# A change to a kernel

A Trainium2 kernel in Tile for eight cores. Each change is traced through the code before it is run; then its result is given, and at the end why.

## The inputs

From the reference program:

~~~python
D_MODEL = 1024
BATCH = 1
SEQ = 1024
DEPTH = 2
GRID_W = 64
HEAD_DIM = D_MODEL // 16
GROUP_W = 4 * HEAD_DIM
MIX_WIDTH = 4 * GROUP_W
N_HEADS_A = 4
N_KV_A = 2
GQA_GROUP = N_HEADS_A // N_KV_A
N_HEADS_B = 4
MLA_Q_RANK = 3 * HEAD_DIM
MLA_KV_RANK = 2 * HEAD_DIM
MLA_NOPE = HEAD_DIM
MLA_ROPE = HEAD_DIM // 2
MLA_V = HEAD_DIM
N_HEADS_C = 4
DIFF_QK = HEAD_DIM // 2
DIFF_V = HEAD_DIM
N_HEADS_D = 4
NA_ROWS_MAX = 8
NA_COLS = 16
D_FF = 4 * D_MODEL
Q_BLOCK = 128
ROPE_BASE = 10000.0
EPS = 1e-6
A_COLS = (N_HEADS_A + 2 * N_KV_A) * HEAD_DIM
B_COLS = MLA_Q_RANK + MLA_KV_RANK + MLA_ROPE
C_COLS = 3 * GROUP_W
D_COLS = 3 * GROUP_W
IN_COLS = A_COLS + B_COLS + C_COLS + D_COLS
SPLITS = (A_COLS, A_COLS + B_COLS, A_COLS + B_COLS + C_COLS)
kernel_name = 'hybrid_parallel_heads_encoder'
_drawn_inputs = setup_float32
def setup_float32(seed: int = 0) -> dict:
    key = jax.random.key(0)
    ks = jax.random.split(key, 26)
    L = DEPTH
    def dense(k, fan_in, fan_out):
        return jax.random.normal(k, (L, fan_in, fan_out), jnp.float32) * fan_in ** -0.5
    def gain(k, dim):
        return 1.0 + 0.02 * jax.random.normal(k, (L, dim), jnp.float32)
    def small(k, shape, sc):
        return sc * jax.random.normal(k, shape, jnp.float32)
    return {
        'x': jax.random.normal(ks[0], (BATCH, SEQ, D_MODEL), jnp.float32),
        'norm_mix_pre': gain(ks[1], D_MODEL),
        'norm_mix_post': gain(ks[2], D_MODEL),
        'norm_mlp_pre': gain(ks[3], D_MODEL),
        'norm_mlp_post': gain(ks[4], D_MODEL),
        'w_in': dense(ks[5], D_MODEL, IN_COLS),
        'a_q_norm': gain(ks[6], HEAD_DIM),
        'a_k_norm': gain(ks[7], HEAD_DIM),
        'b_cq_norm': gain(ks[8], MLA_Q_RANK),
        'b_ckv_norm': gain(ks[9], MLA_KV_RANK),
        'b_w_uq': dense(ks[10], MLA_Q_RANK, N_HEADS_B * (MLA_NOPE + MLA_ROPE)),
        'b_w_ukv': dense(ks[11], MLA_KV_RANK, N_HEADS_B * (MLA_NOPE + MLA_V)),
        'c_lambda_q1': small(ks[12], (L, DIFF_QK), 0.1),
        'c_lambda_k1': small(ks[13], (L, DIFF_QK), 0.1),
        'c_lambda_q2': small(ks[14], (L, DIFF_QK), 0.1),
        'c_lambda_k2': small(ks[15], (L, DIFF_QK), 0.1),
        'd_rel_bias': small(ks[16], (L, N_HEADS_D, 2 * NA_ROWS_MAX - 1, 2 * NA_COLS - 1), 0.1),
        'g_out_a': gain(ks[17], GROUP_W),
        'g_out_b': gain(ks[18], GROUP_W),
        'g_out_c': gain(ks[19], DIFF_V),
        'g_out_d': gain(ks[20], GROUP_W),
        'w_out': dense(ks[21], MIX_WIDTH, D_MODEL),
        'w_up': dense(ks[22], D_MODEL, D_FF),
        'w_down': dense(ks[23], D_FF, D_MODEL),
    }
def setup_float32(seed=0):
    import zlib
    import numpy as np
    out = dict(_drawn_inputs(seed))
    spreads = {}
    factors = {'norm_mix_post': 2.98,
     'norm_mlp_pre': 3.546,
     'norm_mlp_post': 3.646,
     'a_q_norm': 7.639,
     'a_k_norm': 7.103,
     'b_cq_norm': 8.0,
     'b_ckv_norm': 3.879,
     'c_lambda_q2': 3.657,
     'c_lambda_k2': 2.975,
     'g_out_a': 5.992,
     'g_out_b': 6.314,
     'g_out_c': 8.0,
     'g_out_d': 6.119}
    for name, (base, spread) in spreads.items():
        noise = np.random.default_rng([zlib.crc32(name.encode()), seed]).standard_normal(out[name].shape)
        drawn = base * np.exp(spread * noise) if base else spread * noise
        out[name] = __import__('jax').numpy.asarray(drawn.astype(out[name].dtype))
    for name, factor in factors.items():
        out[name] = (out[name] * factor).astype(out[name].dtype)
    return out
def setup_inputs():
    return {k: jnp.asarray(v).astype(jnp.bfloat16) for k, v in setup_float32(0).items()}
~~~

## The kernel

This version passes the check below. Parts that the changes do not touch are left out, as marked.

~~~python
import math
import numpy as np
# ... lines 3 to 8 stand in the diff
AX = mybir.AxisListType.X
BF = dt.bfloat16
HF = dt.float16
F32 = dt.float32
# ... lines 13 to 21 stand in the diff
    inv = 10000.0 ** (-np.arange(0, 32, 2, dtype=np.float32) / 32)
    inv = inv.astype(np.float32)
    def cs(pos):
        a = pos.astype(np.float32)[:, None] * inv[None, :]
        return np.cos(a).astype(np.float32), np.sin(a).astype(np.float32)
    cr, sr = cs(t // 64)
    cc, sc = cs(t % 64)
    ropeA = np.concatenate([cr, cr, cc, cc, -sr, sr, -sc, sc], 1)
# ... lines 30 to 32 left out
    rope = np.concatenate([ropeA, ropeB], 1).astype(np.float32)
# ... lines 34 to 55 left out
    sq = np.concatenate([eye, eye[::-1], bdiag], 1)
# ... lines 57 to 67 left out
    return dict(rope=rope, aq=aq.reshape(32, 512).astype(np.float16), ak=ak.reshape(32, 4096).astype(np.float16),
                sq=sq.astype(np.float16), mask=mask.reshape(1024, 640).astype(b16),
                zero=np.zeros((136, 128), b16))
def kernel(tc, ins, outs):
    nc = tc.nc
    tb = {k: nc.inline_tensor(v, name="tbl_" + k) for k, v in _tables().items()}
    from contextlib import ExitStack
    with ExitStack() as es:
        cp = es.enter_context(tc.tile_pool(name="const", bufs=1))
        wp = es.enter_context(tc.tile_pool(name="wts", bufs=12))
        gp = es.enter_context(tc.tile_pool(name="gat", bufs=1))
        ap_ = es.enter_context(tc.tile_pool(name="act", bufs=1))
        sp = es.enter_context(tc.tile_pool(name="small", bufs=2))
        pp = es.enter_context(tc.tile_pool(name="psum", bufs=1, space=bass.MemoryType.PSUM))
        dp = es.enter_context(tc.tile_pool(name="dram", bufs=1, space=bass.MemoryType.DRAM))
        _body(tc, nc, ins, outs, tb, cp, wp, gp, ap_, sp, pp, dp)
def _body(tc, nc, ins, outs, tb, cp, wp, gp, ap_, sp, pp, dp):
    P = 128
    pid = nc.sync.partition_id()
# ... lines 87 to 102 stand in the diff
    def wdma(out, in_):
        ins_ = nc.sync.dma_start(out=out, in_=in_)
        if len(last) >= 3:
            tc.add_manual_dep(ins_.ins, last[-3].ins.name,
                              mybir.DependencyInfo(mybir.DependencyClass.Sync, mybir.DependencyReason.DATA),
                              reason="throttle")
        last.append(ins_)
    def load_win(l, lo, hi):
        w = hi - lo
        t = wp.tile([P, 8, w], BF, tag="w", name="w_in_c")
        wdma(t[:], ins["w_in"][l].rearrange("(k p) n -> p k n", p=P)[:, :, lo:hi])
        return t
    def load_win_all(l):
        c = {}
        for nm, lo, hi in (("ck", 1120, 1376), ("cv", 1376, 1632), ("bkv", 704, 864), ("akv", 256, 512),
                           ("dk", 1888, 2144), ("dv", 2144, 2400), ("cq", 864, 1120), ("bq", 512, 704),
                           ("aq", 0, 256), ("dq", 1632, 1888)):
            c[nm] = load_win(l, lo, hi)
# ... lines 121 to 160 stand in the diff
    VA = gp.tile([P, 8, 130], HF, name="VA")
    VB = gp.tile([P, 8, 260], HF, name="VB")
    VC = gp.tile([P, 8, 260], HF, name="VC")
    VD = gp.tile([P, 8, 260], HF, name="VD")
    VDw = gp.tile([P, 5, 260], HF, name="VDw")
    nc.gpsimd.memset(KA[64:65], 1.0)
    nc.gpsimd.memset(KB[96:97], 1.0)
    nc.gpsimd.memset(KDw[64:65], 1.0)
    for m in (0, 64):
        nc.gpsimd.memset(KC[m + 32:m + 33], 1.0)
        nc.sync.dma_start(out=KC[m + 33:m + 37].rearrange("p r h f -> p (r h f)"), in_=tb["ak"][bass.ds(pid * 4, 4), :])
    KAo = gp.tile([64, 2, 128], HF, name="KAo")
    KBo = gp.tile([96, 4, 128], HF, name="KBo")
    KCo = gp.tile([P, 4, 128], HF, name="KCo")
    KDo = gp.tile([64, 4, 128], HF, name="KDo")
    VAo = gp.tile([P, 2, 65], HF, name="VAo")
    VBo = gp.tile([P, 4, 65], HF, name="VBo")
    VCo = gp.tile([P, 4, 65], HF, name="VCo")
    VDo = gp.tile([P, 4, 65], HF, name="VDo")
# ... lines 180 to 182 left out
    QA = gp.tile([65, 4, 128], HF, name="QA")
    QB = gp.tile([97, 4, 128], HF, name="QB")
    QC = gp.tile([P, 4, 128], HF, name="QC")
    QD = gp.tile([65, 4, 128], HF, name="QD")
    nc.gpsimd.memset(QC[:], 0.0)
# ... lines 188 to 244 stand in the diff
        transpose8(xn, gain, hT)
        return hT
    def transpose8(src, gain, dst, ks=range(8)):
# ... lines 248 to 263 stand in the diff
                pat = "R p h f -> S p R h f" if len(in_.shape) == 3 else "R p f -> S p R f"
                inc = cc.remote_dma_broadcast_einops(out, in_, remote_sem=s, repeat=pat)
                waits.setdefault(key, []).append((s, inc, out))
            def arrive(key):
                for s, inc, o in waits[key]:
                    cc.wait_inc(s, inc, acquire=[o])
            def projT(w, ncol):
                ps = PS("S", "pT")
                for j in range(ncol // 128):
                    for k in range(8):
                        nc.tensor.matmul(ps[:, 128 * j:128 * j + 128], lhsT=w[:, k, 128 * j:128 * j + 128], rhs=hT[:, k], start=(k == 0), stop=(k == 7))
                return ps
            def proj(w, ncol):
                ps = PS("S", "pj")
# ... lines 278 to 291 left out
            def d_scatter(dst, ps, scale):
                for g in range(2):
                    o = dst[0:64].rearrange("p (j g) f -> p j g f", g=2)[:, :, g]
                    i = ps[64 * g:64 * g + 64, 0:256].rearrange("p (j f) -> p j f", f=128)
                    if g % 2 == 0:
                        nc.scalar.mul(o, i, scale)
                    else:
                        nc.vector.tensor_scalar(o, i, scale, None, AL.mult)
            ps = projT(win["ck"], 256)
            c_scatter(KCo, ps, 1.0)
            bcast("C", KC[0:32], KCo[0:32])
            bcast("C", KC[64:96], KCo[64:96])
            ps = proj(win["cv"], 256)
# ... lines 305 to 326 stand in the diff
                nc.tensor.matmul(pk[0:64, 128 * h:128 * h + 128], lhsT=wukv[:, l, 128 * h:128 * h + 64], rhs=ckvT[:], start=True, stop=True)
            nc.tensor.matmul(pr_[64:96, 0:128], lhsT=krb[:], rhs=ident, start=True, stop=True)
            nc.scalar.copy(KBo[0:64].rearrange("p h f -> p (h f)"), pk[0:64, :])
            nc.vector.tensor_copy(KBo[64:96], pr_[64:96, 0:128].rearrange("p (o f) -> p o f", o=1).to_broadcast([32, 4, 128]))
            bcast("B", KB[0:96], KBo[:])
            pv = PS("T", "pvb")
            nc.tensor.matmul(pv[:, 0:256], lhsT=ckvT[:], rhs=wukv[:, l].rearrange("p (h d) -> p h d", d=128)[:, :, 64:128], start=True, stop=True)
# ... lines 334 to 349 stand in the diff
                xv = xn[:, 0:n].rearrange("p h (a b c) -> p h a b c", a=2, b=2)
                tv = t2[:, 0:n].rearrange("p h (a b c) -> p h a b c", a=2, b=2)
# ... lines 352 to 360 stand in the diff
            ko = a_rope(ps, 2, 1, "k")
            pt = PS("T", "kaT")
            for h in range(2):
                nc.tensor.matmul(pt[0:64, 128 * h:128 * h + 128], lhsT=ko[:, h], rhs=ident, start=True, stop=True)
            nc.scalar.copy(KAo[:].rearrange("p h f -> p (h f)"), pt[0:64, 0:256])
            bcast("A", KA[0:64], KAo[:])
            ps = projT(win["dk"], 256)
            d_scatter(KDo, ps, 1.0)
            bcast("D", KD[:], KDo[:])
            ps = proj(win["dv"], 256)
            vcopy(VDo, ps, 0, 4)
            bcast("D", VD[:], VDo[:].rearrange("p h d -> p (h d)"))
            nc.gpsimd.memset(QC[32:33], 0.0)
            nc.gpsimd.memset(QC[96:97], 0.0)
# ... lines 375 to 399 stand in the diff
            nc.vector.tensor_mul(q2[:, :, 16:32], pqv[:, :, 64:80], bcr(rope[:, 176:192], 16))
            nc.vector.tensor_add(qo[:, :, 64:96], q1[:], q2[:])
            pt = PS("T", "qbT")
            for h in range(4):
                nc.tensor.matmul(pt[0:96, 128 * h:128 * h + 128], lhsT=qo[:, h], rhs=ident, start=True, stop=True)
            nc.scalar.copy(QB[0:96].rearrange("p h f -> p (h f)"), pt[0:96, :])
            ps = proj(win["aq"], 256)
            qa = a_rope(ps, 4, 0, "q")
            pt = PS("T", "qaT")
            for h in range(4):
                nc.tensor.matmul(pt[0:64, 128 * h:128 * h + 128], lhsT=qa[:, h], rhs=ident, start=True, stop=True)
# ... lines 411 to 416 stand in the diff
                wdma(t[:], ins["w_out"][l].rearrange("(k p) n -> p k n", p=P)[:, 2 * i:2 * i + 2])
                W[l]["out"].append(t)
            osb = ap_.tile([P, 1024], HF, tag="osb", bufs=2, name="osb")
            def maxrow(nm, cols, Q, row):
                pt = PS("T", "nmT")
                for i, h in enumerate(cols):
                    nc.tensor.matmul(pt[row:row + 1, 128 * i:128 * i + 128], lhsT=nm[:, h:h + 1], rhs=ident, start=True, stop=True)
# ... lines 424 to 430 stand in the diff
                nc.tensor.matmul(ps[:], lhsT=ident, rhs=bdiag, start=True, stop=True, skip_group_check=True)
                for h in range(4):
                    nc.tensor.matmul(ps[:, 128 * h:128 * h + 128], lhsT=QC[b:b + 37, h], rhs=KCo[b:b + 37, h], start=False, stop=True, skip_group_check=True)
                nc.vector.tensor_reduce(mx[:, 4 * m:4 * m + 4, 0:1], ps[:].rearrange("p (h f) -> p h f", f=128), AX, AL.max)
            arrive("C")
            for h in range(4):
                for c in range(2):
                    pss = []
                    for m in range(2):
                        b = 64 * m
                        ps = PS("S", "sC")
                        nc.tensor.matmul(ps[:], lhsT=QC[b:b + 37, h], rhs=KC[b:b + 37, 4 * c:4 * c + 4, h], start=True, stop=True)
# ... lines 443 to 449 stand in the diff
            pvs = [PS("V", "pvC") for _ in range(2)]
            for kb in range(9):
                for m in range(2):
                    b = 64 * m
                    st = PS("T", "stC")
                    if kb == 0:
                        nc.tensor.matmul(st[:], lhsT=ident, rhs=bdiag, start=True, stop=True, skip_group_check=True)
                    for h in range(4):
                        kt = KCo[b:b + 37, h] if kb == 0 else KC[b:b + 37, kb - 1, h]
                        nc.tensor.matmul(st[:, 128 * h:128 * h + 128], lhsT=kt, rhs=QC[b:b + 37, h], start=(kb > 0), stop=True, skip_group_check=True)
                    PT = ap_.tile([P, 4, 128], HF, tag="PT", bufs=4, name="PT")
                    nc.scalar.activation(PT[:].rearrange("p h f -> p (h f)"), st[:], AF.Exp)
# ... lines 462 to 482 stand in the diff
            nc.vector.tensor_scalar(r[:, 0:4], r[:, 0:4], 1.0 - li, None, AL.mult)
# ... lines 484 to 510 stand in the diff
                for kb in range(8):
                    st = PS("T", "stA")
                    for g in range(0, 4, hk):
                        nc.tensor.matmul(st[:, 128 * g:128 * (g + hk)], lhsT=K[0:kd + 1, kb, g // hk], rhs=Q[0:kd + 1, g:g + hk], start=True, stop=True)
                    PT = ap_.tile([P, 4, 128], HF, tag="PT", bufs=4, name="PT")
                    nc.scalar.activation(PT[:].rearrange("p h f -> p (h f)"), st[:], AF.Exp)
                    for h in range(4):
# ... lines 518 to 542 stand in the diff
                for h in range(4):
# ... lines 544 to 598 stand in the diff
~~~

## The check

Each version is built for the chip and then run in the instruction-level simulator with its race detector on. The run must end, and the outputs must be finite and agree with the reference within bounds. A version can fail by a data race, a semaphore race, a deadlock, NaN or inf, wrong values, a read of memory that it has not written, or a refusal by the build. The simulator fills memory that was never written with NaN and refuses most reads of bytes that still belong to an earlier tile. Tile gives a tile its slot at its first write; tiles of one tag take their slots in the order in which the code first writes them, while other ready work may be reordered; a deadlock over slots is found when the kernel is built.

## Change 1, to the kernel above

~~~diff
--- before.py
+++ after.py
@@ -3,6 +3,7 @@
 import ml_dtypes
 import concourse.bass as bass
 from concourse import mybir
+from concourse.libnrt import PhysicalAddress, get_dma_mask_from_physical, logical_to_physical_core_id
 dt = mybir.dt
 AF = mybir.ActivationFunctionType
 AL = mybir.AluOpType
@@ -13,9 +14,16 @@
 L = 2
 EPS = 1e-6
 NEG = -30000.0
+NARM = 256
+def phys(logical, parity):
+    return logical_to_physical_core_id(logical, parity, trn_type="TRN2")
 ALL8 = [list(range(8))]
 def input_shard_spec():
-    return {"x": (None, ("core_a", "core_b", "hbm"), None)}
+    return {
+        "x": (None, ("core_a", "core_b", "hbm"), None),
+        "w_up": (None, None, ("core_b", "hbm")),
+        "w_down": (None, ("core_b", "hbm"), None),
+    }
 def _tables():
     b16 = ml_dtypes.bfloat16
     t = np.arange(1024)
@@ -87,16 +95,24 @@
     pidg = nc.gpsimd.partition_id()
     sbg = nc.gpsimd.snap((0x33321000 >> (pidg * 4)) & 3, min_val=0, max_val=3)
     zrow = nc.sync.snap(((0x01222234 >> (pid * 4)) & 7) * 2, min_val=0, max_val=8)
+    def SP(shape, dtype, name):
+        big = math.prod(shape[1:]) * (4 if dtype == F32 else 2) >= 768
+        return sp.tile(shape, dtype, name=name, bufs=1 if big else 2)
     PS = lambda tag, name: pp.tile([P, 512], F32, tag=tag, bufs={"S": 3, "T": 3, "V": 2}[tag], name=name)
     x = ap_.tile([P, 1024], F32, name="xres")
     xb = ap_.tile([P, 1024], BF, tag="yt", bufs=2, name="xb")
     nc.sync.dma_start(out=xb[:], in_=ins["x"][0])
     sqt = cp.tile([P, 768], HF, name="sqt")
-    nc.scalar.dma_start(out=sqt[:], in_=tb["sq"][:, :])
+    nc.scalar.dma_start(out=sqt[:, 0:128], in_=tb["sq"][:, 0:128])
     ident, J, bdiag = sqt[:, 0:128], sqt[:, 128:256], sqt[:, 256:768]
-    gcol = cp.tile([P, L, 2, 8], BF, name="gcol")
-    for l in range(L):
-        nc.scalar.dma_start(out=gcol[:, l, 0], in_=ins["norm_mix_pre"][l].rearrange("(k p) -> p k", p=P))
+    R1 = cp.tile([32, 128], BF, name="R1")
+    nc.gpsimd.memset(R1[:], 0.0)
+    nc.scalar.dma_start(out=R1[0:16], in_=ins["norm_mix_pre"].rearrange("l (k p) -> (l k) p", p=P))
+    nc.scalar.dma_start(out=R1[16:18], in_=ins["b_ckv_norm"][:, :])
+    nc.scalar.dma_start(out=R1[18:20], in_=ins["b_cq_norm"][:, 0:128])
+    nc.scalar.dma_start(out=R1[20:22, 0:64], in_=ins["b_cq_norm"][:, 128:192])
+    G1 = cp.tile([P, 32], F32, name="G1")
+    G2 = cp.tile([P, 32], F32, name="G2")
     half = cp.tile([P, 8], F32, name="half")
     nc.vector.memset(half[:], -0.5)
     last = []
@@ -121,40 +137,42 @@
         return c
     W = [dict(), dict()]
     W[0]["in"] = load_win_all(0)
+    def pb(nme, n):
+        a_ = ins[nme][0:1, 0:1]
+        return bass.AP(a_.tensor, a_.offset, [[0, P], [n, L], [1, n]])
+    q = nc.scalar
     rope = cp.tile([P, 256], F32, name="rope")
     nc.sync.dma_start(out=rope[:], in_=tb["rope"][bass.ds(pid * 128, 128), :])
+    wuq = cp.tile([P, L, 2, 384], BF, name="wuq")
+    wukv = cp.tile([P, L, 512], BF, name="wukv")
+    q.dma_start(out=wukv[:], in_=ins["b_w_ukv"].rearrange("l p n -> p l n"))
+    gag = cp.tile([P, L, 2, 64], BF, name="gag")
+    q.dma_start(out=gag[:, :, 1], in_=pb("a_k_norm", 64))
+    q.dma_start(out=gag[:, :, 0], in_=pb("a_q_norm", 64))
+    q.dma_start(out=wuq[:, :, 0], in_=ins["b_w_uq"][:, 0:128, :].rearrange("l p n -> p l n"))
+    q.dma_start(out=wuq[0:64, :, 1], in_=ins["b_w_uq"][:, 128:192, :].rearrange("l p n -> p l n"))
+    q.dma_start(out=sqt[:, 128:768], in_=tb["sq"][:, 128:768])
+    lamv = cp.tile([P, L, 4, 32], BF, name="lamv")
+    for i, nme in enumerate(("c_lambda_q1", "c_lambda_k1", "c_lambda_q2", "c_lambda_k2")):
+        q.dma_start(out=lamv[:, :, i], in_=pb(nme, 32))
     mask = cp.tile([P, 640], BF, name="mask")
     nc.sync.dma_start(out=mask[:], in_=tb["mask"][bass.ds(pid * 128, 128), :])
-    for l in range(L):
-        nc.scalar.dma_start(out=gcol[:, l, 1], in_=ins["norm_mlp_pre"][l].rearrange("(k p) -> p k", p=P))
-    gag = cp.tile([P, L, 2, 64], BF, name="gag")
-    lamv = cp.tile([P, L, 4, 32], BF, name="lamv")
-    gout = cp.tile([P, L, 8], BF, name="gout")
-    gB = cp.tile([P, L, 3], BF, name="gB")
-    wuq = cp.tile([P, L, 2, 384], BF, name="wuq")
-    wukv = cp.tile([P, L, 512], BF, name="wukv")
+    R2 = cp.tile([32, 128], BF, name="R2")
+    nc.gpsimd.memset(R2[:], 0.0)
+    q.dma_start(out=R2[0:16], in_=ins["norm_mlp_pre"].rearrange("l (k p) -> (l k) p", p=P))
+    for i, nme in enumerate(("g_out_a", "g_out_b", "g_out_d")):
+        q.dma_start(out=R2[16 + 4 * i:20 + 4 * i], in_=ins[nme].rearrange("l (k p) -> (l k) p", p=P))
+    for i in range(2):
+        q.dma_start(out=R2[28:30, 64 * i:64 * i + 64], in_=ins["g_out_c"][:, :])
     gpost = cp.tile([P, L, 2, 1024], BF, name="gpost")
-    q = nc.scalar
-    for l in range(L):
-        q.dma_start(out=gag[:, l, 0], in_=ins["a_q_norm"][l:l + 1, :].partition_broadcast(P).rearrange("p a d -> p (a d)"))
-        q.dma_start(out=gag[:, l, 1], in_=ins["a_k_norm"][l:l + 1, :].partition_broadcast(P).rearrange("p a d -> p (a d)"))
-        for i, nme in enumerate(("c_lambda_q1", "c_lambda_k1", "c_lambda_q2", "c_lambda_k2")):
-            q.dma_start(out=lamv[:, l, i], in_=ins[nme][l:l + 1, :].partition_broadcast(P).rearrange("p a d -> p (a d)"))
-        q.dma_start(out=gB[:, l, 0:1], in_=ins["b_cq_norm"][l, 0:128].rearrange("(p o) -> p o", o=1))
-        q.dma_start(out=gB[0:64, l, 1:2], in_=ins["b_cq_norm"][l, 128:192].rearrange("(p o) -> p o", o=1))
-        q.dma_start(out=gB[:, l, 2:3], in_=ins["b_ckv_norm"][l].rearrange("(p o) -> p o", o=1))
-        q.dma_start(out=wuq[:, l, 0], in_=ins["b_w_uq"][l, 0:128, :])
-        q.dma_start(out=wuq[0:64, l, 1], in_=ins["b_w_uq"][l, 128:192, :])
-        q.dma_start(out=wukv[:, l], in_=ins["b_w_ukv"][l])
-        for i, nme in ((0, "g_out_a"), (2, "g_out_b"), (6, "g_out_d")):
-            q.dma_start(out=gout[:, l, i:i + 2], in_=ins[nme][l].rearrange("(k p) -> p k", p=P))
-        for i in (4, 5):
-            for hh in range(2):
-                q.dma_start(out=gout[64 * hh:64 * hh + 64, l, i:i + 1], in_=ins["g_out_c"][l].rearrange("(p o) -> p o", o=1))
-        q.dma_start(out=gpost[:, l, 0], in_=ins["norm_mix_post"][l:l + 1, :].partition_broadcast(P).rearrange("p a d -> p (a d)"))
-        q.dma_start(out=gpost[:, l, 1], in_=ins["norm_mlp_post"][l:l + 1, :].partition_broadcast(P).rearrange("p a d -> p (a d)"))
+    q.dma_start(out=gpost[:, :, 0], in_=pb("norm_mix_post", 1024))
+    q.dma_start(out=gpost[:, :, 1], in_=pb("norm_mlp_post", 1024))
+    hin = [gp.tile([P, 8, 128], HF, name="hin%d" % i) for i in range(3)]
+    pin = [gp.tile([P, 1024], HF, name="pin%d" % i) for i in range(3)]
+    id16 = cp.tile([P, 128], HF, name="id16")
+    nc.scalar.mul(id16[:], ident, 16.0)
     KA = gp.tile([65, 8, 2, 128], HF, name="KA")
-    KB = gp.tile([97, 8, 4, 128], HF, name="KB")
+    KB = gp.tile([P, 8, 4, 128], HF, name="KB")
     KC = gp.tile([P, 8, 4, 128], HF, name="KC")
     KD = gp.tile([64, 8, 4, 128], HF, name="KD")
     KDw = gp.tile([65, 5, 4, 128], HF, name="KDw")
@@ -188,57 +206,65 @@
     for m in (0, 64):
         nc.gpsimd.memset(KCo[m + 32:m + 33], 1.0)
         nc.sync.dma_start(out=QC[m + 33:m + 37].rearrange("p h f -> p (h f)"), in_=tb["aq"][bass.ds(pid * 4, 4), :])
-    Z = dp.tile([L, 4, 34, 128], BF, name="Z")
-    Bq = cp.tile([P, L, 4, 640], BF, name="Bq")
-    for l in range(L):
-        nc.sync.dma_start(out=Z[l].rearrange("h r (a c) -> (h r a) c", c=128), in_=tb["zero"][:, :])
-        nc.sync.dma_start(out=Z[l, :, 2:17, 48:79], in_=ins["d_rel_bias"][l])
+    Z = [dp.tile([4, 34, 128], BF, name="Z%d" % l) for l in range(L)]
+    Bq = [cp.tile([P, 4, 640], BF, name="Bq%d" % l) for l in range(L)]
+    def load_bias(l):
+        nc.sync.dma_start(out=Z[l][:].rearrange("h r (a c) -> (h r a) c", c=128), in_=tb["zero"][:, :])
+        nc.sync.dma_start(out=Z[l][:, 2:17, 48:79], in_=ins["d_rel_bias"][l])
         for h in range(4):
             for b in range(2):
-                base = Z[l, h, bass.ds(zrow + b, 10), 0:64]
+                base = Z[l][h, bass.ds(zrow + b, 10), 0:64]
                 src = bass.AP(base.tensor, base.offset, [[1, 64], [128, 10], [1, 64]])
-                nc.sync.dma_start(out=Bq[64 * b:64 * b + 64, l, h].rearrange("p (t k) -> p t k", k=64), in_=src)
+                nc.sync.dma_start(out=Bq[l][64 * b:64 * b + 64, h].rearrange("p (t k) -> p t k", k=64), in_=src)
     mkb = mask[:].rearrange("p (o n) -> p o n", o=1).to_broadcast([P, 4, 640])
-    for l in range(L):
-        nc.gpsimd.tensor_tensor(Bq[:, l], Bq[:, l], mkb, AL.add)
+    nc.vector.tensor_copy(x[:], xb[:])
     tabA = cp.tile([P, L, 2, 2, 64], F32, name="tabA")
-    for l in range(L):
-        for i in range(2):
+    def make_tabA(l):
+        for i in (1, 0):
             g = gag[:, l, i]
             sc_ = 0.125 if i == 0 else 1.0
-            nc.vector.scalar_tensor_tensor(tabA[:, l, i, 0], rope[:, 0:64], sc_, g, AL.mult, AL.mult)
+            nc.gpsimd.tensor_tensor(tabA[:, l, i, 0], rope[:, 0:64], g, AL.mult)
             gv = g.rearrange("p (a b c) -> p a b c", a=2, b=2)
             rv = rope[:, 64:128].rearrange("p (a b c) -> p a b c", a=2, b=2)
             ov = tabA[:, l, i, 1].rearrange("p (a b c) -> p a b c", a=2, b=2)
             for b in range(2):
-                nc.vector.scalar_tensor_tensor(ov[:, :, b], rv[:, :, b], sc_, gv[:, :, 1 - b], AL.mult, AL.mult)
+                nc.gpsimd.tensor_tensor(ov[:, :, b], rv[:, :, b], gv[:, :, 1 - b], AL.mult)
+            if i == 0:
+                nc.gpsimd.tensor_scalar(tabA[:, l, i], tabA[:, l, i], sc_, None, AL.mult)
     lam = cp.tile([P, L], F32, name="lam")
-    for l in range(L):
-        pr = sp.tile([P, 2, 32], F32, name="pr")
+    def make_lam(l):
+        pr = SP([P, 2, 32], F32, name="pr")
         lv = lamv[:, l].rearrange("p (a b) d -> p a b d", b=2)
         nc.vector.tensor_mul(pr[:], lv[:, :, 0], lv[:, :, 1])
-        s2 = sp.tile([P, 2], F32, name="s2")
+        s2 = SP([P, 2], F32, name="s2")
         nc.vector.reduce_sum(s2[:], pr[:], axis=AX)
-        e2 = sp.tile([P, 2], F32, name="e2")
+        e2 = SP([P, 2], F32, name="e2")
         nc.scalar.activation(e2[:], s2[:], AF.Exp)
         li = 0.8 - 0.6 * math.exp(-0.3 * l)
         nc.vector.scalar_tensor_tensor(lam[:, l:l + 1], e2[:, 0:1], li, e2[:, 1:2], AL.add, AL.subtract)
-    nc.vector.tensor_copy(x[:], xb[:])
+    def cols(R, G):
+        pt = PS("T", "cols")
+        nc.tensor.matmul(pt[:, 0:32], lhsT=R[:], rhs=ident[0:32, 0:32], start=True, stop=True)
+        nc.vector.tensor_copy(G[:], pt[:, 0:32])
+    cols(R1, G1)
+    def gather(l, key):
+        return {"A": G2[:, 16 + 2 * l:18 + 2 * l], "B": G2[:, 20 + 2 * l:22 + 2 * l],
+                "D": G2[:, 24 + 2 * l:26 + 2 * l], "C": G2[:, 28 + l:29 + l]}[key]
     def rstd_of(ss, n, scale):
-        t = sp.tile([P, 8], F32, name="rt")
+        t = SP([P, 8], F32, name="rt")
         nc.vector.tensor_scalar(t[:, 0:n], ss, scale, EPS, AL.mult, AL.add)
-        r = sp.tile([P, 8], F32, name="rr")
+        r = SP([P, 8], F32, name="rr")
         nc.gpsimd.tensor_tensor(r[:, 0:n], t[:, 0:n], half[:, 0:n], AL.pow)
         return r
-    junk = ap_.tile([P, 512], F32, name="junk")
+    junk = ap_.tile([P, 512], BF, name="junk")
     def norm_T(src, gain):
-        ss = sp.tile([P, 2], F32, name="ssx")
+        ss = SP([P, 2], F32, name="ssx")
         for i in range(2):
             nc.scalar.activation(junk[:], src[:, 512 * i:512 * i + 512], AF.Square, accum_out=ss[:, i:i + 1])
-        st = sp.tile([P, 1], F32, name="sst")
+        st = SP([P, 1], F32, name="sst")
         nc.vector.tensor_add(st[:], ss[:, 0:1], ss[:, 1:2])
         r = rstd_of(st[:], 1, 1.0 / 1024)
-        xn = ap_.tile([P, 1024], HF, tag="xn", bufs=2, name="xn")
+        xn = ap_.tile([P, 1024], HF, tag="xn", bufs=1, name="xn")
         hT = ap_.tile([P, 8, 128], HF, tag="hT", bufs=2, name="hT")
         for i in range(2):
             nc.vector.tensor_scalar(xn[:, 512 * i:512 * i + 512], src[:, 512 * i:512 * i + 512], r[:, 0:1], None, AL.mult)
@@ -248,16 +274,17 @@
         ks = list(ks)
         for c in range(0, len(ks), 4):
             kk = ks[c:c + 4]
+            g = gain[:, c:c + len(kk)] if gain.shape[1] > 1 else gain
             ps = PS("T", "tp")
             for i, k in enumerate(kk):
                 nc.tensor.matmul(ps[:, 128 * i:128 * i + 128], lhsT=src[:, 128 * k:128 * k + 128], rhs=ident, start=True, stop=True)
             nc.vector.tensor_tensor(dst[:, kk[0]:kk[0] + len(kk)], ps[:, 0:128 * len(kk)].rearrange("p (k f) -> p k f", f=128),
-                                    gain[:, kk[0]:kk[0] + len(kk)].rearrange("p (k o) -> p k o", o=1).to_broadcast([P, len(kk), 128]), AL.mult)
+                                    g.rearrange("p (k o) -> p k o", o=1).to_broadcast([P, len(kk), 128]), AL.mult)
     for l in range(L):
         with tc.collective(replica_groups=ALL8, shared_outs=[t[:] for t in (KA, KB, KC, KD, VA, VB, VC, VD)], sems=9) as cc:
             sems = list(cc.sems)
             win = W[l]["in"]
-            hT = norm_T(x, gcol[:, l, 0])
+            hT = norm_T(x, G1[:, 8 * l:8 * l + 8])
             waits = {}
             def bcast(key, out, in_):
                 s = sems.pop(0)
@@ -305,22 +332,22 @@
             vcopy(VCo, ps, 0, 4)
             bcast("C", VC[:], VCo[:].rearrange("p h d -> p (h d)"))
             ps = proj(win["bkv"], 160)
-            ss = sp.tile([P, 1], F32, name="ssb")
+            ss = SP([P, 1], F32, name="ssb")
             nc.scalar.activation(junk[:, 0:128], ps[:, 0:128], AF.Square, accum_out=ss[:])
             r = rstd_of(ss[:], 1, 1.0 / 128)
-            ckv = sp.tile([P, 128], HF, name="ckv")
+            ckv = SP([P, 128], HF, name="ckv")
             nc.vector.tensor_scalar(ckv[:], ps[:, 0:128], r[:, 0:1], None, AL.mult)
-            kr = sp.tile([P, 32], F32, name="kr")
-            krs = sp.tile([P, 32], F32, name="krs")
-            krb = sp.tile([P, 32], HF, name="krb")
+            kr = SP([P, 32], F32, name="kr")
+            krs = SP([P, 32], F32, name="krs")
+            krb = SP([P, 32], HF, name="krb")
             nc.vector.tensor_mul(kr[:], ps[:, 128:160], rope[:, 192:224])
             nc.vector.tensor_mul(krs[:, 0:16], ps[:, 144:160], rope[:, 224:240])
             nc.vector.tensor_mul(krs[:, 16:32], ps[:, 128:144], rope[:, 240:256])
             nc.vector.tensor_add(krb[:], kr[:], krs[:])
             pt = PS("T", "ckvT")
             nc.tensor.matmul(pt[:, 0:128], lhsT=ckv[:], rhs=ident, start=True, stop=True)
-            ckvT = sp.tile([P, 128], HF, name="ckvT")
-            nc.vector.tensor_scalar(ckvT[:], pt[:, 0:128], gB[:, l, 2:3], None, AL.mult)
+            ckvT = SP([P, 128], HF, name="ckvT")
+            nc.vector.tensor_scalar(ckvT[:], pt[:, 0:128], G1[:, 16 + l:17 + l], None, AL.mult)
             pk = PS("S", "pk")
             pr_ = PS("T", "pkr")
             for h in range(4):
@@ -334,16 +361,16 @@
             vcopy(VBo, pv, 0, 4)
             bcast("B", VB[:], VBo[:].rearrange("p h d -> p (h d)"))
             def a_rope(ps, n, i, name):
-                sq_ = sp.tile([P, 256], F32, name="asq")
+                sq_ = SP([P, 256], F32, name="asq")
                 nc.scalar.activation(sq_[:, 0:64 * n], ps[:, 0:64 * n], AF.Square)
-                ss = sp.tile([P, 4], F32, name="ass")
+                ss = SP([P, 4], F32, name="ass")
                 nc.vector.reduce_sum(ss[:, 0:n], sq_[:, 0:64 * n].rearrange("p (h d) -> p h d", d=64), axis=AX)
                 r = rstd_of(ss[:, 0:n], n, 1.0 / 64)
-                xn = sp.tile([P, 4, 64], F32, name="axn")
+                xn = SP([P, 4, 64], F32, name="axn")
                 nc.vector.tensor_tensor(xn[:, 0:n], ps[:, 0:64 * n].rearrange("p (h d) -> p h d", d=64),
                                         r[:, 0:n].rearrange("p (h o) -> p h o", o=1).to_broadcast([P, n, 64]), AL.mult)
-                t1 = sp.tile([P, 4, 64], F32, name="at1")
-                t2 = sp.tile([P, 4, 64], F32, name="at2")
+                t1 = SP([P, 4, 64], F32, name="at1")
+                t2 = SP([P, 4, 64], F32, name="at2")
                 bc = lambda t: t.rearrange("p (o d) -> p o d", o=1).to_broadcast([P, n, 64])
                 nc.vector.tensor_mul(t1[:, 0:n], xn[:, 0:n], bc(tabA[:, l, i, 0]))
                 sv = tabA[:, l, i, 1].rearrange("p (a b c) -> p a b c", a=2, b=2)
@@ -352,9 +379,10 @@
                 for b in range(2):
                     nc.gpsimd.tensor_tensor(tv[:, :, :, b], xv[:, :, :, 1 - b],
                                             sv[:, :, b].rearrange("p (o a) c -> p o a c", o=1).to_broadcast([P, n, 2, 16]), AL.mult)
-                o = sp.tile([P, 4, 64], HF, name="aro")
+                o = SP([P, 4, 64], HF, name="aro")
                 nc.vector.tensor_add(o[:, 0:n], t1[:, 0:n], t2[:, 0:n])
                 return o
+            make_tabA(l)
             ps = proj(win["akv"], 256)
             vcopy(VAo, ps, 128, 2)
             bcast("A", VA[:], VAo[:].rearrange("p h d -> p (h d)"))
@@ -375,25 +403,25 @@
             ps = projT(win["cq"], 256)
             c_scatter(QC, ps, 32.0 ** -0.5)
             ps = proj(win["bq"], 192)
-            ss = sp.tile([P, 1], F32, name="ssq")
+            ss = SP([P, 1], F32, name="ssq")
             nc.scalar.activation(junk[:, 0:192], ps[:, 0:192], AF.Square, accum_out=ss[:])
             r = rstd_of(ss[:], 1, 1.0 / 192)
-            cq = sp.tile([P, 192], HF, name="cq")
+            cq = SP([P, 192], HF, name="cq")
             nc.vector.tensor_scalar(cq[:], ps[:, 0:192], r[:, 0:1], None, AL.mult)
             pt = PS("T", "cqT")
             nc.tensor.matmul(pt[:, 0:128], lhsT=cq[:, 0:128], rhs=ident, start=True, stop=True)
             nc.tensor.matmul(pt[0:64, 128:256], lhsT=cq[:, 128:192], rhs=ident, start=True, stop=True)
-            cqT = sp.tile([P, 2, 128], HF, name="cqT")
-            nc.vector.tensor_scalar(cqT[:, 0], pt[:, 0:128], gB[:, l, 0:1], None, AL.mult)
-            nc.vector.tensor_scalar(cqT[0:64, 1], pt[0:64, 128:256], gB[0:64, l, 1:2], None, AL.mult)
+            cqT = SP([P, 2, 128], HF, name="cqT")
+            nc.vector.tensor_scalar(cqT[:, 0], pt[:, 0:128], G1[:, 18 + l:19 + l], None, AL.mult)
+            nc.vector.tensor_scalar(cqT[0:64, 1], pt[0:64, 128:256], G1[0:64, 20 + l:21 + l], None, AL.mult)
             pq = PS("S", "pqb")
             nc.tensor.matmul(pq[:, 0:384], lhsT=cqT[:, 0], rhs=wuq[:, l, 0], start=True, stop=False)
             nc.tensor.matmul(pq[:, 0:384], lhsT=cqT[0:64, 1], rhs=wuq[0:64, l, 1], start=False, stop=True)
-            qo = sp.tile([P, 4, 96], HF, name="qo")
+            qo = SP([P, 4, 96], HF, name="qo")
             pqv = pq[:, 0:384].rearrange("p (h d) -> p h d", d=96)
             nc.scalar.mul(qo[:, :, 0:64], pqv[:, :, 0:64], 96.0 ** -0.5)
-            q1 = sp.tile([P, 4, 32], F32, name="q1")
-            q2 = sp.tile([P, 4, 32], F32, name="q2")
+            q1 = SP([P, 4, 32], F32, name="q1")
+            q2 = SP([P, 4, 32], F32, name="q2")
             bcr = lambda t, n: t.rearrange("p (o d) -> p o d", o=1).to_broadcast([P, 4, n])
             nc.vector.tensor_mul(q1[:], pqv[:, :, 64:96], bcr(rope[:, 128:160], 32))
             nc.vector.tensor_mul(q2[:, :, 0:16], pqv[:, :, 80:96], bcr(rope[:, 160:176], 16))
@@ -411,6 +439,10 @@
             nc.scalar.copy(QA[0:64].rearrange("p h f -> p (h f)"), pt[0:64, :])
             ps = projT(win["dq"], 256)
             d_scatter(QD, ps, 0.125)
+            make_lam(l)
+            load_bias(l)
+            if l == 0:
+                cols(R2, G2)
             W[l]["out"] = []
             for i in range(4):
                 t = wp.tile([P, 2, 1024], BF, tag="w", name="w_out_c")
@@ -424,7 +456,7 @@
                 nc.vector.tensor_copy(Q[row:row + 1].rearrange("p h f -> p (h f)"), pt[row:row + 1, :])
             def pv_mm(pv, PT, h, V, start):
                 nc.tensor.matmul(pv[:, 65 * h:65 * h + 65], lhsT=PT[:, h], rhs=V, start=start, stop=True, skip_group_check=True)
-            mx = sp.tile([P, 8, 3], F32, name="mxC")
+            mx = SP([P, 8, 3], F32, name="mxC")
             for m in range(2):
                 b = 64 * m
                 ps = PS("S", "sCo")
@@ -443,7 +475,7 @@
                         pss.append(ps)
                     for m in range(2):
                         nc.vector.reduce_max(mx[:, 4 * m + h, 1 + c:2 + c], pss[m][:], axis=AX)
-            nm = sp.tile([P, 8], HF, name="nmC")
+            nm = SP([P, 8], HF, name="nmC")
             nc.vector.tensor_reduce(nm[:], mx[:], AX, AL.max, negate=True)
             for m in range(2):
                 maxrow(nm, range(4 * m, 4 * m + 4), QC, 64 * m + 32)
@@ -462,21 +494,21 @@
                     for h in range(4):
                         V = VCo[:, h] if kb == 0 else VC[:, kb - 1, 65 * h:65 * h + 65]
                         pv_mm(pvs[m], PT, h, V, kb == 0 and h == 0)
-            rs = sp.tile([P, 2, 4], F32, name="rsC")
+            rs = SP([P, 2, 4], F32, name="rsC")
             tv_ = []
             for m in range(2):
                 pvv = pvs[m][:, 0:260].rearrange("p (h d) -> p h d", d=65)
                 nc.vector.reciprocal(rs[:, m], pvv[:, :, 64])
                 if m == 1:
                     nc.vector.tensor_scalar(rs[:, 1], rs[:, 1], lam[:, l:l + 1], None, AL.mult)
-                t_ = sp.tile([P, 4, 64], F32, name="tC%d" % m)
+                t_ = SP([P, 4, 64], F32, name="tC%d" % m)
                 nc.vector.tensor_tensor(t_[:], pvv[:, :, 0:64], rs[:, m].rearrange("p (h o) -> p h o", o=1).to_broadcast([P, 4, 64]), AL.mult)
                 tv_.append(t_)
-            oc = sp.tile([P, 4, 64], F32, name="oc")
+            oc = SP([P, 4, 64], F32, name="oc")
             nc.vector.tensor_sub(oc[:], tv_[0][:], tv_[1][:])
-            sq_ = sp.tile([P, 4, 64], F32, name="ocsq")
+            sq_ = SP([P, 4, 64], F32, name="ocsq")
             nc.vector.tensor_mul(sq_[:], oc[:], oc[:])
-            ss = sp.tile([P, 4], F32, name="ssC")
+            ss = SP([P, 4], F32, name="ssC")
             nc.vector.reduce_sum(ss[:], sq_[:], axis=AX)
             r = rstd_of(ss[:], 4, 1.0 / 64)
             li = 0.8 - 0.6 * math.exp(-0.3 * l)
@@ -484,27 +516,27 @@
             nc.vector.tensor_tensor(osb[:, 512:768].rearrange("p (h d) -> p h d", d=64), oc[:],
                                     r[:, 0:4].rearrange("p (h o) -> p h o", o=1).to_broadcast([P, 4, 64]), AL.mult)
             mT = ap_.tile([P, 8, 128], HF, tag="mT", bufs=2, name="mT")
-            transpose8(osb, gout[:, l], mT, (4, 5))
+            transpose8(osb, gather(l, "C"), mT, (4, 5))
             def finish(pv, off):
                 pvv = pv[:, 0:260].rearrange("p (h d) -> p h d", d=65)
-                rs = sp.tile([P, 4], F32, name="rsF")
+                rs = SP([P, 4], F32, name="rsF")
                 nc.vector.reciprocal(rs[:], pvv[:, :, 64])
-                o = sp.tile([P, 4, 64], F32, name="oF")
+                o = SP([P, 4, 64], F32, name="oF")
                 nc.vector.tensor_tensor(o[:], pvv[:, :, 0:64], rs[:].rearrange("p (h o) -> p h o", o=1).to_broadcast([P, 4, 64]), AL.mult)
-                ss = sp.tile([P, 1], F32, name="ssF")
+                ss = SP([P, 1], F32, name="ssF")
                 nc.scalar.activation(junk[:, 0:256], o[:].rearrange("p h d -> p (h d)"), AF.Square, accum_out=ss[:])
                 r = rstd_of(ss[:], 1, 1.0 / 256)
                 nc.vector.tensor_scalar(osb[:, off:off + 256], o[:].rearrange("p h d -> p (h d)"), r[:, 0:1], None, AL.mult)
-                transpose8(osb, gout[:, l], mT, (off // 128, off // 128 + 1))
+                transpose8(osb, gather(l, {0: "A", 256: "B", 768: "D"}[off]), mT, (off // 128, off // 128 + 1))
             for key, K, V, Q, kd, hk in (("B", KB, VB, QB, 96, 1), ("A", KA, VA, QA, 64, 2)):
                 arrive(key)
-                mx = sp.tile([P, 4, 2], F32, name="mxA")
+                mx = SP([P, 4, 2], F32, name="mxA")
                 for h in range(4):
                     for c in range(2):
                         ps = PS("S", "sA")
                         nc.tensor.matmul(ps[:], lhsT=Q[0:kd, h], rhs=K[0:kd, 4 * c:4 * c + 4, h // hk], start=True, stop=True)
                         nc.vector.reduce_max(mx[:, h, c:c + 1], ps[:], axis=AX)
-                nm = sp.tile([P, 4], HF, name="nmA")
+                nm = SP([P, 4], HF, name="nmA")
                 nc.vector.tensor_reduce(nm[:], mx[:], AX, AL.max, negate=True)
                 maxrow(nm, range(4), Q, kd)
                 pv = PS("V", "pvA")
@@ -518,25 +550,26 @@
                         hv = h // hk
                         pv_mm(pv, PT, h, V[:, kb, 65 * hv:65 * hv + 65], kb == 0 and h == 0)
                 finish(pv, 256 if key == "B" else 0)
+            nc.gpsimd.tensor_tensor(Bq[l][:], Bq[l][:], mkb, AL.add)
             arrive("D")
             nc.gpsimd.dma_start(out=KDw[0:64], in_=KD[:, bass.ds(sbg, 5)])
             nc.gpsimd.dma_start(out=VDw[:], in_=VD[:, bass.ds(sbg, 5)])
-            mx = sp.tile([P, 4, 2], F32, name="mxA")
+            mx = SP([P, 4, 2], F32, name="mxA")
             for h in range(4):
                 for c, (k0, k1) in enumerate(((0, 4), (4, 5))):
                     n = 128 * (k1 - k0)
                     ps = PS("S", "sD")
-                    nc.tensor.matmul(ps[:, 0:n], lhsT=J, rhs=Bq[:, l, h, 128 * k0:128 * k1], start=True, stop=False)
+                    nc.tensor.matmul(ps[:, 0:n], lhsT=J, rhs=Bq[l][:, h, 128 * k0:128 * k1], start=True, stop=False)
                     nc.tensor.matmul(ps[:, 0:n], lhsT=QD[0:64, h], rhs=KDw[0:64, k0:k1, h], start=False, stop=True)
                     nc.vector.reduce_max(mx[:, h, c:c + 1], ps[:, 0:n], axis=AX)
-            nm = sp.tile([P, 4], HF, name="nmA")
+            nm = SP([P, 4], HF, name="nmA")
             nc.vector.tensor_reduce(nm[:], mx[:], AX, AL.max, negate=True)
             maxrow(nm, range(4), QD, 64)
             pv = PS("V", "pvA")
             for kb in range(5):
                 st = PS("T", "stD")
                 for h in range(4):
-                    nc.tensor.matmul(st[:, 128 * h:128 * h + 128], lhsT=Bq[:, l, h, 128 * kb:128 * kb + 128], rhs=J, start=True, stop=False)
+                    nc.tensor.matmul(st[:, 128 * h:128 * h + 128], lhsT=Bq[l][:, h, 128 * kb:128 * kb + 128], rhs=J, start=True, stop=False)
                     nc.tensor.matmul(st[:, 128 * h:128 * h + 128], lhsT=KDw[:, kb, h], rhs=QD[:, h], start=False, stop=True)
                 PT = ap_.tile([P, 4, 128], HF, tag="PT", bufs=4, name="PT")
                 nc.scalar.activation(PT[:].rearrange("p h f -> p (h f)"), st[:], AF.Exp)
@@ -544,55 +577,81 @@
                     pv_mm(pv, PT, h, VDw[:, kb, 65 * h:65 * h + 65], kb == 0 and h == 0)
             finish(pv, 768)
         def post(ys, g):
-            ss = sp.tile([P, 2], F32, name="ssy")
+            ss = SP([P, 2], F32, name="ssy")
             for i in range(2):
                 nc.scalar.activation(junk[:], ys[i][:], AF.Square, accum_out=ss[:, i:i + 1])
-            st = sp.tile([P, 1], F32, name="sty")
+            st = SP([P, 1], F32, name="sty")
             nc.vector.tensor_add(st[:], ss[:, 0:1], ss[:, 1:2])
             r = rstd_of(st[:], 1, 1.0 / 1024)
             for i in range(2):
                 t = ap_.tile([P, 512], F32, tag="yt", bufs=2, name="yt")
                 nc.vector.scalar_tensor_tensor(t[:], ys[i][:], r[:, 0:1], g[:, 512 * i:512 * i + 512], AL.mult, AL.mult)
                 nc.vector.tensor_add(x[:, 512 * i:512 * i + 512], x[:, 512 * i:512 * i + 512], t[:])
-        up = []
-        for c in range(16):
+        up, dn = [], []
+        for c in range(4):
             t = wp.tile([P, 8, 256], BF, tag="w", name="w_up_c")
             wdma(t[:], ins["w_up"][l].rearrange("(k p) n -> p k n", p=P)[:, :, 256 * c:256 * c + 256])
             up.append(t)
+        for c in range(4):
+            t = wp.tile([P, 2, 1024], BF, tag="w", name="w_dn_c")
+            wdma(t[:], ins["w_down"][l].rearrange("(k p) n -> p k n", p=P)[:, 2 * c:2 * c + 2])
+            dn.append(t)
         ys = [PS("S", "y") for _ in range(2)]
         order = (4, 5, 2, 3, 0, 1, 6, 7)
         for n in range(2):
             for i, k in enumerate(order):
                 nc.tensor.matmul(ys[n][:], lhsT=mT[:, k], rhs=W[l]["out"][k // 2][:, k % 2, 512 * n:512 * n + 512], start=(i == 0), stop=(i == 7))
         post(ys, gpost[:, l, 0])
-        hT = norm_T(x, gcol[:, l, 1])
-        dn = []
-        for c in range(16):
-            t = wp.tile([P, 2, 1024], BF, tag="w", name="w_dn_c")
-            wdma(t[:], ins["w_down"][l].rearrange("(k p) n -> p k n", p=P)[:, 2 * c:2 * c + 2])
-            dn.append(t)
-        if l + 1 < L:
-            W[l + 1]["in"] = load_win_all(l + 1)
-        fT = ap_.tile([P, 32, 128], BF, tag="fT", bufs=1, name="fT")
-        for g in range(8):
-            ps = PS("T", "up")
-            for j in range(4):
-                c, jj = (4 * g + j) // 2, j % 2
+        last_layer = l == L - 1
+        XO = [KC[:].rearrange("p r h f -> p r (h f)").bitcast(BF), KB[:].rearrange("p r h f -> p r (h f)").bitcast(BF)]
+        so = [t[:] for t in hin + pin] + ([KC[:], KB[:]] if last_layer else [])
+        with tc.collective(replica_groups=ALL8, shared_outs=so, sems=8 if last_layer else 6) as cc:
+            hs, psm = cc.sems[0:3], cc.sems[3:6]
+            hT = norm_T(x, G2[:, 8 * l:8 * l + 8])
+            def send(items):
+                for arm in tc.SwitchCoreId([mybir.EngineType.Pool], n=NARM):
+                    base = arm.logical - arm.logical % 8
+                    for peer, o, i, sem in items(arm.logical % 8):
+                        ps_, pd_ = (phys(base + r, arm.node_id_4 & 1) for r in (arm.logical % 8, peer))
+                        to = PhysicalAddress.from_phys(pd_)
+                        cc.remote_dma(o, i, remote_sem=sem, pid=to.pnc, routing_id=to.rid, dma_engine_mask=get_dma_mask_from_physical(ps_, pd_))
+            send(lambda r: [(r ^ s_, hin[s_ - 1][:], hT[:], hs[s_ - 1]) for s_ in (1, 2, 3)])
+            if not last_layer:
+                W[l + 1]["in"] = load_win_all(l + 1)
+            fT = ap_.tile([P, 8, 4, 128], BF, tag="fT", bufs=1, name="fT")
+            for s_ in range(4):
+                if s_:
+                    cc.wait_inc(hs[s_ - 1], 16, acquire=[hin[s_ - 1][:]])
+                src = hin[s_ - 1] if s_ else hT
+                for g in range(2):
+                    ps = PS("T", "up")
+                    for j in range(4):
+                        c, jj = (4 * g + j) // 2, j % 2
+                        for k in range(8):
+                            nc.tensor.matmul(ps[:, 128 * j:128 * j + 128], lhsT=up[c][:, k, 128 * jj:128 * jj + 128], rhs=src[:, k], start=(k == 0), stop=(k == 7))
+                    pv_ = ps[:].rearrange("p (j f) -> p j f", f=128)
+                    nc.vector.scalar_tensor_tensor(fT[:, 4 * g:4 * g + 4, s_], pv_, 0.0, pv_, AL.max, AL.mult)
+            for s_ in (1, 2, 3, 0):
+                ys = [PS("ST"[s_ % 2], "y") for _ in range(2)]
                 for k in range(8):
-                    nc.tensor.matmul(ps[:, 128 * j:128 * j + 128], lhsT=up[c][:, k, 128 * jj:128 * jj + 128], rhs=hT[:, k], start=(k == 0), stop=(k == 7))
-            rl = ap_.tile([P, 512], F32, tag="rl", bufs=2, name="rl")
-            nc.scalar.activation(rl[:], ps[:], AF.Relu)
-            nc.vector.tensor_mul(fT[:, 4 * g:4 * g + 4].rearrange("p k f -> p (k f)"), rl[:], rl[:])
-        ys = [PS("S", "y") for _ in range(2)]
-        for k in range(32):
-            for n in range(2):
-                nc.tensor.matmul(ys[n][:], lhsT=fT[:, k], rhs=dn[k // 2][:, k % 2, 512 * n:512 * n + 512], start=(k == 0), stop=(k == 31))
-        post(ys, gpost[:, l, 1])
-    xo = ap_.tile([P, 1024], BF, tag="yt", bufs=2, name="xo")
-    nc.vector.tensor_copy(xo[:], x[:])
-    allx = [wp.tile([P, 8, 256], BF, tag="w", name="allx") for _ in range(4)]
-    with tc.collective(replica_groups=ALL8, shared_outs=[t[:] for t in allx], sems=4) as cc:
-        incs = [cc.remote_dma_broadcast_einops(allx[i][:], xo[:, 256 * i:256 * i + 256], remote_sem=cc.sems[i], repeat="R p f -> S p R f") for i in range(4)]
-        for i in range(4):
-            cc.wait_inc(cc.sems[i], incs[i], acquire=[allx[i][:]])
-            nc.sync.dma_start(out=outs[0][0].rearrange("(r p) f -> p r f", p=P)[:, :, 256 * i:256 * i + 256], in_=allx[i][:])
+                    for n in range(2):
+                        nc.tensor.matmul(ys[n][:], lhsT=fT[:, k, s_], rhs=dn[k // 2][:, k % 2, 512 * n:512 * n + 512], start=(k == 0), stop=(k == 7 and s_ > 0), skip_group_check=True)
+                if s_:
+                    po = ap_.tile([P, 1024], HF, tag="po", bufs=2, name="po")
+                    nc.scalar.mul(po[:, 0:512], ys[0][:], 1.0 / 16)
+                    nc.vector.tensor_scalar(po[:, 512:1024], ys[1][:], 1.0 / 16, None, AL.mult)
+                    send(lambda r: [(r ^ s_, pin[s_ - 1][:], po[:], psm[s_ - 1])])
+            for s_ in (1, 2, 3):
+                cc.wait_inc(psm[s_ - 1], 16, acquire=[pin[s_ - 1][:]])
+                for n in range(2):
+                    nc.tensor.matmul(ys[n][:], lhsT=id16[:], rhs=pin[s_ - 1][:, 512 * n:512 * n + 512], start=False, stop=(s_ == 3), skip_group_check=True)
+            post(ys, gpost[:, l, 1])
+            if last_layer:
+                ov = outs[0][0].rearrange("(r p) f -> p r f", p=P)
+                xo = ap_.tile([P, 1024], BF, tag="yt", bufs=2, name="xo")
+                sems = cc.sems[6:8]
+                for i in range(2):
+                    nc.vector.tensor_copy(xo[:, 512 * i:512 * i + 512], x[:, 512 * i:512 * i + 512])
+                    inc = cc.remote_dma_broadcast_einops(XO[i], xo[:, 512 * i:512 * i + 512], remote_sem=sems[i], repeat="R p f -> S p R f")
+                    cc.wait_inc(sems[i], inc, acquire=[XO[i]])
+                    nc.sync.dma_start(out=ov[:, :, 512 * i:512 * i + 512], in_=XO[i])
~~~

### Trace

1. The hunks, in order.
- Imports, `NARM`, `phys`, and `w_up`/`w_down` sharded four ways over `("core_b", "hbm")`.
- `SP` gives small-pool tiles of 768 bytes or more one buffer. `sqt` loads in two parts. `R1`/`G1` replace the `norm_mix_pre` half of `gcol` and `gB`.
- The broadcast loads of gains and lambdas go through `pb`. `R2`/`G2` replace `gout` and the `norm_mlp_pre` half of `gcol`. `hin`, `pin` and `id16` are new. `KB` grows to 128 partitions.
- `Z` and `Bq` become lists filled by `load_bias(l)`. `make_tabA`, `make_lam` and `cols` are functions. `junk` turns BF and `xn` has one buffer.
- `transpose8` indexes the gain from its own column 0.
- The attention part uses the new gains and adds the mask to `Bq[l]` later.
- The MLP is rewritten: exchange of `hT`, sharded up and down products, exchange of partials, and output through `KC`/`KB`.

2. Gains. `R1` is zeroed on all 32 rows. Rows 0–15 then take `norm_mix_pre`, 16–17 `b_ckv_norm`, 18–19 and 20–21 the halves of `b_cq_norm`. `lhsT=R[:]` is [32,128] and `rhs=ident[0:32, 0:32]`, so `G1` column j is row j. The reads `8*l`, `16+l`, `18+l`, `20+l` agree. `R2` rows 16, 20 and 24 hold A, B and D at four rows each, and 28–29 hold C twice across. `gather` matches. For C the gain is [P,1], so the branch `else gain` broadcasts it over both k. `cols(R2, G2)` precedes the first `gather` in layer 0.

3. Moved tables. `make_tabA(l)` precedes `a_rope(ps, 2, 1, "k")`, and `make_lam(l)` precedes the read of `lam`. `load_bias(l)` writes all 128 partitions of `Bq[l]` (b = 0, 1) for four heads before the mask add and the J matmul. The GpSimd table work reads and writes SBUF only, each lane on its own partition. No unwritten read shows here.

4. Does SBUF still fit? Added: `hin`+`pin` 12288, `po` 4096, `id16` 256, `R1`+`R2` 512, `G1`+`G2` 256, in all 17408 bytes. Removed: `rl` 4096, one `xn` 2048, half of `junk` 1024, nine 1024-byte small tiles, one `qo` 768, and `gcol`/`gout`/`gB` 108, in all 17260. Net growth is 148 bytes.
The visible total is const 31528, weights 49152, gat 72740, act 39936 and small 17720, which makes 211076. The Trainium skill gives 224 KiB less 16 KiB, or about 208 KiB. The visible remainder is about 1,750 bytes before rounding of tiny tiles. Lines 180–182 are left out, so the sum is not closed exactly, but nothing printed exceeds it.

5. Weight slots: twelve of 4096 bytes. Ten input tiles precede four of `w_out`, four of `up` and four of `dn`, and the last twelve fill the ring. The next layer's ten loads wait first for `out`, then `up`, then two `dn` tiles. Does any of those releases need the sync queue behind the loads? The up products need `hs` arrivals sent from Pool, and the down products need no DMA from sync behind the loads. No slot cycle appears.

6. PSUM tags: S 3 + T 3 + V 2 = 8 banks. The down loop takes T for s=1, S for 2, T for 3, S for 0, two each. Going from s=1 to s=3, one T is free and the other returns once `po` has copied it. The s=0 pair stays open in S, and nothing asks for S before `post`. The allocation closes.

7. Exchange indices. For r=5, s=3 the peer is 6, and 6^3=5, so each pair uses matching `hin[2]` and `pin[2]`. XOR by 1, 2, 3 stays within one group of four ranks and meets all four shards, if rank bits follow the order used for `x`. Each of the six semaphores receives one send and is waited at 16. `po` has two buffers for three sends; the source is a tile, so the third write carries a dependency on the first send. Peers' readiness rests on `shared_outs`, which names `hin`, `pin` and, in the last layer, `KC` and `KB`. The internals of `remote_dma` are not printed.

8. Accumulation. For s=0, `start=(k == 0)` opens each bank. Then `id16` times `pin` adds with `start=False`, scaling the 1/16 back by 16. Each y half owns a whole bank, so no other start clears its bits. The last identity product has `stop=(s_ == 3)`, and `post` reads afterwards.

9. The output buffers: `XO[i]` is [128, 8, 512] at two bytes, 8192 bytes per partition. `KB` now has the 128 partitions this needs. Each is acquired before its store.

10. Now the activation: `nc.vector.scalar_tensor_tensor(fT[:, 4 * g:4 * g + 4, s_], pv_, 0.0, pv_, AL.max, AL.mult)`, where `pv_ = ps[:].rearrange(...)` and `ps = PS("T", "up")` is PSUM. Both tensor inputs are therefore in PSUM. Is that legal? The Trainium skill's page "PSUM — Partial Sum Buffer" says a VectorE instruction may take at most one tensor input from PSUM, and that with two the second reads as zeros without an error. The pointer-scalar exception does not apply, since 0.0 is an immediate and `pv_` is a full stream.
The removed code used ACT to write `rl` to SBUF, then multiplied `rl` by `rl`, which had no PSUM input. The other printed PSUM users, such as `post` with `ys[i]` and `g`, take one.

11. Following it by hand: at s=0, g=0, the first operand gives max(u, 0) and the second gives 0, so `fT[:, 0:4, 0]` is 0. A middle trip, s=2, g=1, writes zeros to `fT[:, 4:8, 2]`; the last, s=3, g=1, does the same. All 32 blocks are zero.
Every `ys` is then zero, `po` and `pin` are zero, and the sum stays zero. In `post`, ss is 0 and rstd is (1e-6)^-0.5 = 1000, which is finite, and 1000·0 adds nothing. The MLP contribution vanishes in both layers, so the output is finite but lacks two residual terms with large `norm_mlp_post` gains.

12. Weighing. The slots, banks, indices and arrival counts hold on the printed lines. The double PSUM operand fails on every schedule. Whether the build refuses such an operand, or the simulator computes both reads faithfully, is not stated; the skill describes a silent zero. The forecast is finite wrong values, with a build refusal and a pass as the remaining doubts.

Verdict before the run: it gives wrong values (chance of passing: 42 in 100).

### Result

The version was refused by the build.

~~~text
   AssertionError: scalar_tensor_tensor: in0 and in1 cannot both be in PSUM; an instruction reads at most one non-scalar input from PSUM (copy one to SBUF first)
~~~

## Trying a fix

Step 10 found this fault: the message's `in0` and `in1` are both `pv_`, a view of PSUM tile `ps`. The build refuses where step 11 followed zeros. One operand must pass through SBUF; a `yt` slot holds it in fp32 without new space.

~~~diff
--- before.py
+++ after.py
@@ -630,6 +630,8 @@
                         for k in range(8):
                             nc.tensor.matmul(ps[:, 128 * j:128 * j + 128], lhsT=up[c][:, k, 128 * jj:128 * jj + 128], rhs=src[:, k], start=(k == 0), stop=(k == 7))
-                    pv_ = ps[:].rearrange("p (j f) -> p j f", f=128)
-                    nc.vector.scalar_tensor_tensor(fT[:, 4 * g:4 * g + 4, s_], pv_, 0.0, pv_, AL.max, AL.mult)
+                    rl = ap_.tile([P, 512], F32, tag="yt", bufs=2, name="rl")
+                    nc.scalar.activation(rl[:], ps[:], AF.Relu)
+                    rv_ = rl[:].rearrange("p (j f) -> p j f", f=128)
+                    nc.vector.tensor_mul(fT[:, 4 * g:4 * g + 4, s_], rv_, rv_)
             for s_ in (1, 2, 3, 0):
                 ys = [PS("ST"[s_ % 2], "y") for _ in range(2)]
~~~

ScalarE now reads the only PSUM operand, and VectorE squares `rl` from SBUF, as before the change. `rl` needs 2048 bytes, exactly a `yt` slot; the two slots are free after the first `post`, and each `rl` ends at its multiply, so neither space nor slot order should fail. The risk lies in what the refusal hid: the later partial sends, the reuse of `KC` and `KB`, and the SBUF total with lines 180 to 182 unseen. A pass is more likely. Chance of passing: 77 in 100.

The patched version failed with a semaphore race.

~~~text
concourse.bass_interp.WorkerRaceCondition: Worker process crashed during simulation: 1 (exit code 1), 2 (exit code 1), 3 (exit code 1), 4 (exit code 1)
Worker 1 raised bass_rust.SemaphoreRace: core 4 (I-3297) increments semaphore 255:monotonic_255 from 32 to 34 and is ordered neither after Pool (I-1353)'s wait for it >= 32 nor after core 2 (I-1313) (incremented it to 18), core 0 (I-1313) (incremented it to 20), core 4 (I-1313) (incremented it to 22), core 1 (I-1313) (incremented it to 24), core 6 (I-1313) (incremented it to 26), core 3 (I-1313) (incremented it to 28), core 5 (I-1313) (incremented it to 30), core 7 (I-1313) (incremented it to 32), which that wait counted: on hardware it may land first and be what that wait saw instead.
(The other workers' errors are in this exception's `raised`, and on stderr.)
~~~

### A second try, on top of the first

The PSUM fault is gone; the run shows another that it hid. From 16 to 32, I-1313 on all eight cores adds 2 each, so 255 is likely the ready count: attention gives 16, the layer 0 MLP 32, which Pool I-1353 awaits. I-3297, making 34, is then core 4's signal for layer 1's attention. Since the change, the layer 0 MLP sends only by `r ^ s_` with 1, 2, 3, so core 4 hears nothing from cores 0 to 3, and its next signal follows neither their waits nor the increments counted there. This repair brings word from all eight before that signal. A broadcast of `VAo` into `VA` does so; a copy from the final `x` into acquired, next-shared `VA` also places the signal after the `psm` waits.

~~~diff
--- before.py
+++ after.py
@@ -605,7 +605,9 @@
         last_layer = l == L - 1
         XO = [KC[:].rearrange("p r h f -> p r (h f)").bitcast(BF), KB[:].rearrange("p r h f -> p r (h f)").bitcast(BF)]
-        so = [t[:] for t in hin + pin] + ([KC[:], KB[:]] if last_layer else [])
-        with tc.collective(replica_groups=ALL8, shared_outs=so, sems=8 if last_layer else 6) as cc:
+        so = [t[:] for t in hin + pin] + ([KC[:], KB[:]] if last_layer else [VA[:]])
+        with tc.collective(replica_groups=ALL8, shared_outs=so, sems=8 if last_layer else 7) as cc:
             hs, psm = cc.sems[0:3], cc.sems[3:6]
+            if not last_layer:
+                tok = cc.remote_dma_broadcast_einops(VA[:], VAo[:].rearrange("p h d -> p (h d)"), remote_sem=cc.sems[6], repeat="R p f -> S p R f")
             hT = norm_T(x, G2[:, 8 * l:8 * l + 8])
             def send(items):
@@ -649,4 +651,7 @@
                     nc.tensor.matmul(ys[n][:], lhsT=id16[:], rhs=pin[s_ - 1][:, 512 * n:512 * n + 512], start=False, stop=(s_ == 3), skip_group_check=True)
             post(ys, gpost[:, l, 1])
+            if not last_layer:
+                cc.wait_inc(cc.sems[6], tok, acquire=[VA[:]])
+                nc.vector.tensor_copy(VA[:, 0, 0:1], x[:, 0:1])
             if last_layer:
                 ov = outs[0][0].rearrange("(r p) f -> p r f", p=P)
~~~

Each core broadcasts after its own ready wait, and the copy waits for all eight arrivals; the next attention shares `VA`, so its signal should follow the copy. `VA` is dead by then and fully rewritten in layer 1, and no SBUF is added. The seventh semaphore stays below the nine used before. The risks are the reading of 255 as the ready count, a signal placed ahead of the copy, and an unordered pairwise send elsewhere; together they leave a pass only somewhat likelier than not. Chance of passing: 62 in 100.

The patched version passed the check.

The run confirms that both faults are gone for the check; the patched version was not run on a chip. It shows the chain from all eight cores to the next signal to be enough, but does not prove the ready-count reading of 255. The patch adds more order than needed: the copy from `x` holds layer 1's attention signal until after `post`, and `VAo` is sent twice. The second try says that core 4 hears nothing from cores 0 to 3. On its reading of 255, core 4 does get their ready signals for the MLP, but each of them is given before its sender's own wait and so says nothing of that wait. The message gives the core whose wait it is only through its worker number: worker 1 is core 0, which lies in the other group. Neither `VA` hunk was tested alone.

## Why change 1 failed

Two rules decide the case. The first is that a VectorE instruction takes at most one non-scalar input from PSUM; the build enforces it, and the Trainium skill's page "PSUM — Partial Sum Buffer" gives the same limit. Before the change, ScalarE's result `rl` in SBUF kept these lines within it.

The second concerns a count that goes on from one collective to the next. Another core's increment that a `>=` wait did not count is safe only when it is ordered after that wait, or after the increments that the wait counted. A core's signal for the next collective on the same semaphore therefore has to follow each receiver's wait in the last one, or the increments which that wait counted. The attention collectives supply this, since all eight cores broadcast there and each core waits for all arrivals. The old MLP opened no collective between them. The new one names `ALL8` but exchanges `hT` and the partials only inside groups of four, and in layer 0 nothing that a core sends after its ready wait crosses the groups before the next signal.

On a chip. The build refuses this version, so no program exists and nothing reaches a chip.

The trace in hindsight. Step 10 reached the exact line and rule of the first fault. Step 11 then carried zeros through `fT`, `po`, `pin` and `post`, and no run shows any of those values. The check builds first, and its list of failures includes a refusal by the build. Both operands are visibly one PSUM tile when the instruction is made, so an operand check needs nothing from a run.

Step 12 kept refusal as a residual doubt, although a refusal is met before any value is computed, so its forecast and the verdict of wrong values were false. It also called the fault certain on every schedule while the chance of passing stood at 42, which contradicts the finding.

The second fault was in reach of step 7. That step found that XOR by 1, 2, 3 stays within four ranks and that readiness rests on `shared_outs`, and it counted only the six data semaphores. It did not ask what orders one collective's signals after the previous collective's waits on cores outside the group. Step 12 then took the arrival counts as settled. The refusal had hidden this race until the first try let the program run.

Recounted, step 4's 17408 added and 17260 removed bytes hold, a growth of 148. The patched version adds no SBUF to that.

To carry over. When an edit adds or changes a VectorE instruction that reads PSUM, count its non-scalar inputs that lie in PSUM, counting the same tile twice if it is passed twice, and rank a refusal by the build ahead of any value. When a collective over all cores sends data only inside smaller groups, ask what orders each core's next ready signal after the waits of the cores outside its group, or after the increments that those waits counted.
